# A change to a kernel

A Trainium2 kernel in Tile. Each change is traced through the code before it is run; then its result is given, and at the end why.

## The inputs

From the reference program:

~~~python
D_MODEL = 1024
BATCH = 1
SEQ = 1024
DEPTH = 1
N_HEADS = 8
HEAD_DIM = 64
ATTN_WIDTH = N_HEADS * HEAD_DIM
CONV_WIDTH = D_MODEL // 2
CONV_K = 3
FFN_CONV_K = 3
D_FF = 2816
Q_BLOCK = 128
N_MOD = 6
RMS_EPS = 1e-6
NEG_INF = -1e30
IN_SPLITS = [CONV_WIDTH, CONV_WIDTH, CONV_WIDTH,
             ATTN_WIDTH, ATTN_WIDTH, ATTN_WIDTH,
             N_HEADS,
             D_MODEL, D_MODEL]
IN_WIDTH = sum(IN_SPLITS)
IN_OFFSETS = list(np.cumsum(IN_SPLITS)[:-1])
kernel_name = "hybrid_shortconv_fox_convffn_adaln"
_drawn_inputs = setup_inputs
def setup_inputs(seed: int = 0) -> dict:
    key = jax.random.key(seed)
    ks = jax.random.split(key, 17)
    L = DEPTH
    def nrm(k, shape, s):
        return jax.random.normal(k, shape, jnp.float32) * s
    return {
        "x": nrm(ks[0], (BATCH, SEQ, D_MODEL), 1.0),
        "c": nrm(ks[1], (BATCH, D_MODEL), 1.0),
        "w_ada": nrm(ks[2], (L, D_MODEL, N_MOD * D_MODEL), 0.5 * D_MODEL ** -0.5),
        "b_ada": nrm(ks[3], (L, N_MOD * D_MODEL), 0.02),
        "norm1_g": 1.0 + nrm(ks[4], (L, D_MODEL), 0.02),
        "w_in": nrm(ks[5], (L, D_MODEL, IN_WIDTH), D_MODEL ** -0.5),
        "b_f": 3.0 + nrm(ks[6], (L, N_HEADS), 0.5),
        "conv_a_w": nrm(ks[7], (L, CONV_K, CONV_WIDTH), CONV_K ** -0.5),
        "q_norm_g": 1.0 + nrm(ks[8], (L, HEAD_DIM), 0.02),
        "k_norm_g": 1.0 + nrm(ks[9], (L, HEAD_DIM), 0.02),
        "w_branch_a": nrm(ks[10], (L, CONV_WIDTH, D_MODEL), CONV_WIDTH ** -0.5),
        "w_branch_b": nrm(ks[11], (L, ATTN_WIDTH, D_MODEL), ATTN_WIDTH ** -0.5),
        "w_out": nrm(ks[12], (L, D_MODEL, D_MODEL), D_MODEL ** -0.5),
        "norm2_g": 1.0 + nrm(ks[13], (L, D_MODEL), 0.02),
        "w_up": nrm(ks[14], (L, D_MODEL, 2 * D_FF), D_MODEL ** -0.5),
        "conv_ffn_w": nrm(ks[15], (L, FFN_CONV_K, 2 * D_FF), FFN_CONV_K ** -0.5),
        "w_down": nrm(ks[16], (L, D_FF, D_MODEL), D_FF ** -0.5),
    }
def setup_inputs(seed=0):
    import zlib
    import numpy as np
    out = dict(_drawn_inputs(seed))
    spreads = {}
    factors = {'norm1_g': 7.598,
     'b_f': 35.102,
     'q_norm_g': 64.0,
     'k_norm_g': 64.0,
     'norm2_g': 64.0,
     'w_branch_b': 3.641}
    for name, (base, spread) in spreads.items():
        noise = np.random.default_rng([zlib.crc32(name.encode()), seed]).standard_normal(out[name].shape)
        drawn = base * np.exp(spread * noise) if base else spread * noise
        out[name] = __import__('jax').numpy.asarray(drawn.astype(out[name].dtype))
    for name, factor in factors.items():
        out[name] = (out[name] * factor).astype(out[name].dtype)
    return out
~~~

## The kernel

This version passes the check below. Parts that the changes do not touch are left out, as marked.

~~~python
from contextlib import ExitStack
import concourse.bass as bass
import concourse.tile as tile
from concourse import mybir
from concourse.masks import make_identity
from concourse._compat import with_exitstack
F32 = mybir.dt.float32
F32R = mybir.dt.float32r
AF = mybir.ActivationFunctionType
ALU = mybir.AluOpType
AX = mybir.AxisListType
PSUM = bass.MemoryType.PSUM
DRAM = bass.MemoryType.DRAM
P = 128
S = 1024
D = 1024
NT = S // P
ND = D // P
NH = 8
HD = 64
CW = 512
DFF = 2816
NF = DFF // P
EPS = 1e-6
BIG = 1e30
O_CB, O_CC, O_CV, O_Q, O_K, O_V, O_GA, O_GB = 0, 512, 1024, 1536, 2048, 2560, 3080, 4104
@with_exitstack
def tile_hybrid_block(
# ... lines 29 to 43 left out
    norm2_g: bass.AP,
    w_up: bass.AP,
    conv_ffn_w: bass.AP,
    w_down: bass.AP,
    out: bass.AP,
):
    nc = tc.nc
    tensor, vector, scalar, gpsimd, sync = nc.tensor, nc.vector, nc.scalar, nc.gpsimd, nc.sync
    mm = tensor.matmul
    def f32(ap):
        return ap.bitcast(F32)
    cp = ctx.enter_context(tc.tile_pool(name="consts", bufs=1, side="left", reuse_waits="tile"))
    wp = ctx.enter_context(tc.tile_pool(name="weights", bufs=1, side="left", reuse_waits="tile"))
    dp = ctx.enter_context(tc.tile_pool(name="scratch", bufs=1, space=DRAM))
    def wfetch(src, n, m):
        ws = wp.tile([P, 1040], F32, tag="ws", name="ws", bufs=3)
        sync.dma_start(ws[:, : n * m].rearrange("p (n m) -> p n m", n=n), src)
        return ws, n, m
    def wsplit(fetched, eng=vector, pool=None):
        ws, n, m = fetched
        nb = 2 if pool is not None else 4
        wh = (pool or wp).tile([P, 1040], F32R, tag="wh", name="wh", bufs=nb)
        wl = (pool or wp).tile([P, 1040], F32R, tag="wl", name="wl", bufs=nb)
        scalar.activation(wh[:, : n * m], ws[:, : n * m], AF.Copy)
        eng.tensor_tensor(out=wl[:, : n * m], in0=ws[:, : n * m], in1=f32(wh[:, : n * m]), op=ALU.subtract)
        return tuple(t[:, : n * m].rearrange("p (n m) -> p n m", n=n) for t in (wh, wl))
    def wload(src, n, m):
        return wsplit(wfetch(src, n, m))
    def kview(w, c0, m):
        return w[:, c0 : c0 + m].rearrange("(k p) m -> p k m", p=P)
    def mac(acc, wh, wl, xh, xl, halves, start, stop):
        n = 512
        terms = ((wh, xh), (wh, xl), (wl, xh))
        for t, (w, xx) in enumerate(terms):
            for hf in halves:
                sl = slice(hf * n, hf * n + n)
                mm(acc[:, sl], w, xx[:, sl], start=start and t == 0, stop=stop and t == 2)
    ident = cp.tile([P, P], F32, name="ident")
    make_identity(nc, ident)
    ones = cp.tile([P, P], F32, name="ones")
    gpsimd.memset(ones, 1.0)
    upper = cp.tile([P, P], F32, name="upper")
    gpsimd.memset(upper, 1.0)
    gpsimd.affine_select(out=upper, in_=upper, pattern=[[1, P]], compare_op=ALU.is_ge, fill=0.0,
                         base=0, channel_multiplier=-1)
    tri = cp.tile([P, P], F32, name="tri")
    gpsimd.memset(tri, 0.0)
    gpsimd.affine_select(out=tri, in_=tri, pattern=[[-1, P]], compare_op=ALU.is_ge, fill=BIG,
                         base=0, channel_multiplier=1)
    epst = cp.tile([P, 1], F32, name="epst")
    gpsimd.memset(epst, EPS)
    mod = cp.tile([P, 48], F32, name="mod")
    a1 = cp.tile([P, ND], F32, name="a1")
    b1 = cp.tile([P, ND], F32, name="b1")
    a2 = cp.tile([P, ND], F32, name="a2")
    cT = cp.tile([P, ND], F32, name="cT")
    vT = cp.tile([P, 80], F32, name="vT")
    cwT = cp.tile([P, 3, 2 * NF], F32, name="cwT")
    qg = cp.tile([P, 1], F32, name="qg")
    kg = cp.tile([P, 1], F32, name="kg")
    bfb = cp.tile([P, NH], F32, name="bfb")
    ya_d = dp.tile([P, 2, 4, S], F32R, name="ya_d")
    q_d = dp.tile([2, 4, P, S], F32R, name="q_d")
    k_d = dp.tile([2, 4, P, S], F32R, name="k_d")
    v_d = dp.tile([S, NH, P], F32R, name="v_d")
    F_d = dp.tile([NH, NT, P], F32, name="F_d")
    g_d = dp.tile([2, ND, P, S], F32, name="g_d")
    yaw_d = dp.tile([ND, P, S], F32, name="yaw_d")
    psA = ExitStack()
    ps = psA.enter_context(tc.tile_pool(name="psA", bufs=1, space=PSUM, reuse_waits="tile"))
    hS = ExitStack()
    hp = hS.enter_context(tc.tile_pool(name="h", bufs=1, side="left", reuse_waits="tile"))
    hH = hp.tile([P, ND, S], F32R, name="hH")
    hL = hp.tile([P, ND, S], F32R, name="hL")
    def acc_tile(nm):
        return ps.tile([P, S], F32, tag="acc", name=nm, bufs=3)
    def aux_tile(nm):
        return ps.tile([P, 512], F32, tag="aux", name=nm, bufs=2)
    def newton_rsqrt(pool, v, n, nm, root_of=None):
        s = pool.tile([P, n], F32, tag="nr_s", name=nm + "s", bufs=2)
        y = pool.tile([P, n], F32, tag="nr_y", name=nm + "y", bufs=2)
        t = pool.tile([P, n], F32, tag="nr_t", name=nm + "t", bufs=2)
        r = pool.tile([P, n], F32, tag="nr_r", name=nm + "r", bufs=2)
        if root_of:
            scalar.activation(s, root_of[0], AF.Sqrt, scale=root_of[1], bias=epst)
        else:
            scalar.activation(s, v, AF.Sqrt)
        vector.reciprocal(y, s)
# ... lines 132 to 136 left out
    w0p = adaS.enter_context(tc.tile_pool(name="w0", bufs=1, side="right", reuse_waits="tile"))
    ap = adaS.enter_context(tc.tile_pool(name="ada", bufs=1, side="right", reuse_waits="tile"))
    headS = ExitStack()
    xp = headS.enter_context(tc.tile_pool(name="head", bufs=1, side="right", reuse_waits="tile"))
    def rows_in(srcs, nm):
        st = ap.tile([P, P], F32, tag="rows", name=nm, bufs=2)
        o = 0
        for s in srcs:
            scalar.dma_start(st[o : o + s.shape[0], :], s)
            o += s.shape[0]
        return st, o
    def rows_T(rows, nm):
        st, n = rows
        pt = aux_tile(nm + "p")
        tensor.transpose(pt[:, :n], st[:n, :], ident[:n, :n])
        return pt[:, :n]
    def rview(v):
        return v[0].rearrange("(n p) -> n p", p=P)
    def in_fetch(c0):
        return wfetch(kview(w_in[0], c0, P), 8, P)
    def in_tile(c0):
        return wsplit(in_fetch(c0))
    def ada_load(blocks, nm):
        wa = ap.tile([P, 2, 8, P], F32, tag="wa", name="wa" + nm, bufs=3)
        for i, b in enumerate(blocks):
            sync.dma_start(wa[:, i], kview(w_ada[0], b * P, P))
        return wa
    def ada_mul(wa, nm, ks=range(ND), acc=None):
        if acc is None:
            acc = ap.tile([P, 2, P], F32, tag="waacc", name="wc" + nm, bufs=2)
        for k in ks:
            if k == 0:
                vector.tensor_scalar(out=acc, in0=wa[:, :, 0, :], scalar1=cT[:, 0:1], scalar2=None, op0=ALU.mult)
                continue
            vector.scalar_tensor_tensor(out=acc, in0=wa[:, :, k, :], scalar=cT[:, k : k + 1], in1=acc,
                                        op0=ALU.mult, op1=ALU.add)
        return acc
    def ada_sum(acc, nm):
        pm = aux_tile("pm" + nm)
        for i in range(2):
            mm(pm[:, i : i + 1], acc[:, i, :], ones[:, 0:1], start=True, stop=True)
        return pm
# ... lines 179 to 184 left out
    def x_load(j, xt=None):
        if xt is None:
            xt = xp.tile([P, D], F32, tag="xt", name="xt", bufs=5)
        xts.append(xt)
        sync.dma_start(xt, x[0, j * P : (j + 1) * P, :])
    for j in range(5):
        x_load(j)
    x56 = ap.tile([P, 2, 8, P], F32, tag="wa", name="x56", bufs=3)
# ... lines 193 to 199 left out
    a1b = cp.tile([P, ND], F32, name="a1b")
    vector.scalar_tensor_tensor(out=a1b, in0=bada[:, 8:16], scalar=1.0, in1=n1g, op0=ALU.add, op1=ALU.mult)
    cols = lambda i: [o + i * P for o in (O_CC, O_CV, O_CB)]
    xhT = xp.tile([P, ND, S], F32, name="xhT")
    ms = xp.tile([P, NT], F32, name="ms")
    ms2 = xp.tile([P, NT], F32, name="ms2")
    junk = acc_tile("junk")
    was, wc, wf0, ws0 = {}, {}, [], []
    def x_square(j):
        scalar.activation(junk, xts[j], AF.Square, accum_out=ms[:, j : j + 1])
    def x_scale(j):
        js = slice(j, j + 1)
        vector.tensor_scalar(out=ms2[:, js], in0=ms[:, js], scalar1=1.0 / D, scalar2=EPS, op0=ALU.mult, op1=ALU.add)
        r = newton_rsqrt(xp, ms2[:, js], 1, "r1", root_of=(ms[:, js], 1.0 / D))
        gpsimd.tensor_scalar(out=xts[j], in0=xts[j], scalar1=r, scalar2=0.0, op0=ALU.mult, op1=ALU.add)
    def x_turn(j):
        for g in range(2):
            pt = aux_tile("xTp")
            for i in range(4):
                dd = 4 * g + i
                tensor.transpose(pt[:, i * P : (i + 1) * P], xts[j][:, dd * P : (dd + 1) * P], ident)
            dst = xhT[:, 4 * g : 4 * g + 4, j * P : (j + 1) * P]
            src = pt.rearrange("p (a b) -> p a b", a=4)
            if g == 0:
                vector.tensor_copy(dst, src)
            else:
                scalar.activation(dst, src, AF.Copy)
# ... lines 227 to 244 left out
    def h_mod(dd, pm):
        scalar.activation(b1[:, dd : dd + 1], pm[:, 0:1], AF.Identity, bias=bada[:, dd : dd + 1])
        scalar.activation(a1[:, dd : dd + 1], pm[:, 1:2], AF.Identity, scale=n1g[:, dd : dd + 1],
                          bias=a1b[:, dd : dd + 1])
    def h_tile(dd):
        a, b = a1[:, dd : dd + 1], b1[:, dd : dd + 1]
        hf = xp.tile([P, S], F32, tag="xt", name="hf", bufs=5)
        scalar.activation(hH[:, dd, :], xhT[:, dd, :], AF.Identity, scale=a, bias=b)
        gpsimd.tensor_scalar(out=hf, in0=xhT[:, dd, :], scalar1=a, scalar2=b, op0=ALU.mult, op1=ALU.add)
        gpsimd.tensor_tensor(out=hL[:, dd, :], in0=hf, in1=f32(hH[:, dd, :]),
                                                     op=ALU.subtract)
# ... lines 256 to 261 left out
        xh, xl = hH[:, dd, :], hL[:, dd, :]
# ... lines 263 to 276 left out
    def conv_tile(i, accs):
        cc, cv, cb = accs
        ccs = yp.tile([P, S], F32, tag="ccs", name="ccs", bufs=1)
        scalar.activation(ccs, cc, AF.Copy)
        p = yp.tile([P, S], F32, tag="p", name="p", bufs=1)
        vector.tensor_tensor(out=p, in0=cv, in1=ccs, op=ALU.mult)
        y = yp.tile([P, S], F32, tag="y", name="y", bufs=1)
        scalar.activation(y, p, AF.Copy, scale=caw[:, 2, i : i + 1])
# ... lines 285 to 287 left out
        ya = yp.tile([P, S], F32, tag="ya", name="ya", bufs=1)
        vector.tensor_tensor(out=ya, in0=cb, in1=y, op=ALU.mult)
        yh = yp.tile([P, S], F32R, tag="yh", name="yh", bufs=2)
        yl = yp.tile([P, S], F32R, tag="yl", name="yl", bufs=2)
# ... lines 292 to 296 left out
    yp = adaS.enter_context(tc.tile_pool(name="conv", bufs=1, side="right", reuse_waits="tile"))
    conv_tile(0, acc0)
    for nm, dst, src, f in (("rq", qg, q_norm_g, -0.125), ("rk", kg, k_norm_g, 1.0)):
        st = ap.tile([P, P], F32, tag="rows", name=nm, bufs=2)
        for r in range(2):
            sync.dma_start(st[0:1, r * HD : (r + 1) * HD], src)
        pt = aux_tile(nm + "p")
# ... lines 304 to 309 left out
    def mod_rest(b):
        pm = ada_sum(ada_mul(ada_load((b, b + 1), f"m{b}"), f"m{b}"), f"m{b}")
        vector.tensor_tensor(out=mod[:, b : b + 2], in0=pm[:, 0:2], in1=bada[:, b : b + 2], op=ALU.add)
    rest = list(range(16, 48, 2))
    for i in range(1, 4):
        accs = []
# ... lines 316 to 322 left out
        for _ in range(6):
            if rest:
                mod_rest(rest.pop(0))
    t8 = ap.tile([P, ND], F32, name="t8")
    vector.tensor_scalar(out=t8, in0=mod[:, 32:40], scalar1=1.0, scalar2=None, op0=ALU.add)
    vector.tensor_tensor(out=a2, in0=t8, in1=n2g, op=ALU.mult)
    g1, b2, g2 = mod[:, 16:24], mod[:, 24:32], mod[:, 40:48]
    adaS.close()
    bS = ExitStack()
    bp = bS.enter_context(tc.tile_pool(name="qkv", bufs=1, side="right", reuse_waits="tile"))
    def gate_tile(g, e, accs, pool, w=None):
        wh, wl = w or in_tile((O_GA, O_GB)[g] + e * P)
# ... lines 335 to 341 left out
        for hf in range(2):
            gs = pool.tile([P, 512], F32, tag="gs", name="gs", bufs=2)
# ... lines 344 to 350 left out
    def tok_pass(c0, width, evac, ngates=0):
# ... lines 352 to 356 left out
        late = []
        w1 = width // nsub
        for j in range(NT):
            if nsub == 1:
                acc = ps.tile([P, 512], F32, tag="acc", name="tokacc", bufs=3)
# ... lines 362 to 376 left out
        for _ in range(ngates):
# ... lines 378 to 381 left out
    def qk_evac(dst, gain):
        def f(j, outs):
            q = bp.tile([P, 512], F32, tag="q", name="q", bufs=2)
            scalar.activation(q, outs[0], AF.Copy)
            sq = bp.tile([P, 512], F32, tag="sq", name="sq", bufs=2)
            scalar.activation(sq, q, AF.Square)
            ss = bp.tile([P, NH], F32, tag="ss", name="ss", bufs=2)
            vector.tensor_reduce(out=ss, in_=sq.rearrange("p (h d) -> p h d", h=NH), op=ALU.add, axis=AX.X)
            v = bp.tile([P, NH], F32, tag="sv", name="sv", bufs=2)
            vector.tensor_scalar(out=v, in0=ss, scalar1=1.0 / HD, scalar2=EPS, op0=ALU.mult, op1=ALU.add)
            r = newton_rsqrt(bp, v, NH, "rq")
            qn = bp.tile([P, 512], F32, tag="qn", name="qn", bufs=3)
            vector.tensor_tensor(out=qn.rearrange("p (h d) -> p h d", h=NH), in0=q.rearrange("p (h d) -> p h d", h=NH),
                                 in1=r.unsqueeze(2).to_broadcast([P, NH, HD]), op=ALU.mult)
            def turn():
                pt = aux_tile("qT")
                for i in range(4):
                    tensor.transpose(pt[:, i * P : (i + 1) * P], qn[:, i * P : (i + 1) * P], ident)
                qh = bp.tile([P, 4, P], F32R, tag="qh", name="qh", bufs=2)
                ql = bp.tile([P, 4, P], F32R, tag="ql", name="ql", bufs=2)
                ptv = pt.rearrange("p (a b) -> p a b", a=4)
                scalar.activation(qh, ptv, AF.Copy, scale=gain)
                vector.scalar_tensor_tensor(out=ql, in0=ptv, scalar=gain, in1=f32(qh), op0=ALU.mult,
                                            op1=ALU.subtract)
                js = slice(j * P, (j + 1) * P)
                gpsimd.dma_start(f32(dst[0])[:, :, js].rearrange("a p t -> p a t"), f32(qh))
                gpsimd.dma_start(f32(dst[1])[:, :, js].rearrange("a p t -> p a t"), f32(ql))
            return turn
        return f
    zf = bp.tile([P, NT, NH], F32, name="zf")
    def v_evac(j, outs):
        vt = bp.tile([P, NH, 2, HD], F32R, tag="vt", name="vt", bufs=2)
        vs = bp.tile([P, 520], F32, tag="vs", name="vs", bufs=2)
        for i in range(2):
            scalar.activation(vs[:, 260 * i : 260 * i + 260], outs[i], AF.Copy)
        vv = vs[:, :512].rearrange("p (h d) -> p h d", h=NH)
        scalar.activation(vt[:, :, 0, :], vv, AF.Copy)
        vector.tensor_tensor(out=vt[:, :, 1, :], in0=vv, in1=f32(vt[:, :, 0, :]), op=ALU.subtract)
        vector.tensor_tensor(out=zf[:, j, :], in0=vs[:, 512:520], in1=bfb, op=ALU.add)
        gpsimd.dma_start(f32(v_d[j * P : (j + 1) * P]), f32(vt.rearrange("p h a d -> p h (a d)")))
        return lambda: None
    tok_pass(O_V, 520, v_evac)
    def small(nm):
        return bp.tile([P, NT * NH], F32, name=nm)
    z = zf.rearrange("p a b -> p (a b)")
    nz, u, w, lw, m, num, den, rd, lp, lf = (small(n) for n in "nz u w lw m num den rd lp lf".split())
    vector.tensor_scalar(out=nz, in0=z, scalar1=-1.0, scalar2=None, op0=ALU.mult)
    vector.tensor_tensor(out=nz, in0=nz, in1=z, op=ALU.min)
    scalar.activation(u, nz, AF.Exp)
    vector.tensor_scalar(out=w, in0=u, scalar1=1.0, scalar2=None, op0=ALU.add)
# ... lines 432 to 451 left out
    pF = aux_tile("pF")
    tensor.transpose(pF[:64, :P], Fs, ident)
    FT = bp.tile([64, P], F32, name="FT")
    vector.tensor_copy(FT, pF[:64, :P])
    for j in range(NT):
        gpsimd.dma_start(F_d[:, j, :], FT[8 * j : 8 * j + 8, :])
    tok_pass(O_K, 512, qk_evac(k_d, kg))
    tok_pass(O_Q, 512, qk_evac(q_d, qg), 2)
    bS.close()
    psA.close()
    ybS = ExitStack()
    ybp = ybS.enter_context(tc.tile_pool(name="yb", bufs=1, side="right", reuse_waits="tile"))
    yb = ybp.tile([P, 4, S], F32, name="yb")
    cS = ExitStack()
    yap = cS.enter_context(tc.tile_pool(name="ya0", bufs=1, side="right", reuse_waits="tile"))
    at = cS.enter_context(tc.tile_pool(name="attn", bufs=1, side="right", reuse_waits="tile"))
    pc = cS.enter_context(tc.tile_pool(name="psC", bufs=1, space=PSUM, reuse_waits="tile"))
    yaS = ExitStack()
    def gacc():
        return pc.tile([P, 512], F32, tag="gacc", name="gacc", bufs=3)
    def ya_load(pool, hf):
        t = pool.tile([P, 2, 4, 512], F32R, name=f"ya{hf}")
        sync.dma_start(f32(t), f32(ya_d)[:, :, :, hf * 512 : hf * 512 + 512])
        return t
    def fillers():
        def ya_units():
            for _ in range(2):
                for e in range(0, ND, 2):
                    yield lambda e=e: wfetch(kview(w_branch_a[0], e * P, 256), 4, 256)
        fetch = [lambda g=g, e=e: in_fetch((O_GA, O_GB)[g] + e * P) for g, e in gates] + list(ya_units())
        nxt = [wsplit(f()) for f in fetch[:1]]
        fetch = fetch[1:]
        def unit():
            u = nxt.pop(0)
            if fetch:
                nxt.append(wsplit(fetch.pop(0)()))
            return u
# ... lines 489 to 495 left out
        ya1 = ya_load(yaS.enter_context(tc.tile_pool(name="ya1", bufs=1, side="left", reuse_waits="tile")), 1)
        for hf, ya in enumerate((ya0, ya1)):
            for e in range(ND):
# ... lines 499 to 507 left out
                gs = at.tile([P, 512], F32, tag="gs", name="gs", bufs=2)
# ... lines 509 to 511 left out
    fill = fillers()
    def filler(n=1):
        for _ in range(n):
            next(fill, None)
    def attn_load(h):
        pr, r0 = h // 2, HD * (h % 2)
        qHL = at.tile([P, S], F32R, tag="qHL", name="qHL", bufs=2)
        kHH = at.tile([P, S], F32R, tag="kHH", name="kHH", bufs=2)
        kLL = at.tile([P, S], F32R, tag="kLL", name="kLL", bufs=1)
        vh = at.tile([P, NT, P], F32R, tag="vh", name="vh", bufs=2)
        G = at.tile([P, S], F32, tag="G", name="G", bufs=1)
# ... lines 523 to 532 left out
    def attn_scores(i, ld):
        qHL, kHH, kLL, vh, G = ld
        n = (i + 1) * P
        sp = pc.tile([P, S], F32, tag="sp", name="sp", bufs=1)
        for t, kk in enumerate((kHH, kLL)):
# ... lines 538 to 541 left out
        dmask = at.tile([P, P], F32, tag="dm", name="dm", bufs=2)
        gpsimd.tensor_tensor(out=dmask, in0=G[:, i * P : (i + 1) * P], in1=tri, op=ALU.add)
        L = at.tile([P, S], F32, tag="L", name="L", bufs=4)
        m0 = at.tile([P, 1], F32, tag="m0", name="m0", bufs=2)
        lo = i * P
# ... lines 547 to 549 left out
        if i:
            m1 = at.tile([P, 1], F32, tag="m1", name="m1", bufs=2)
            vector.tensor_tensor_reduce(out=L[:, :lo], in0=sp[:, :lo], in1=G[:, :lo], scale=1.0, scalar=3e38,
                                        op0=ALU.add, op1=ALU.min, accum_out=m1)
            mn = at.tile([P, 1], F32, tag="mn", name="mn", bufs=2)
            vector.tensor_tensor(out=mn, in0=m0, in1=m1, op=ALU.min)
        sm = at.tile([P, 1], F32, tag="sm", name="sm", bufs=2)
        scalar.activation(L[:, :n], L[:, :n], AF.Exp, scale=-1.0, bias=mn, accum_out=sm)
        rs = at.tile([P, 1], F32, tag="rs", name="rs", bufs=2)
# ... lines 559 to 561 left out
    def attn_turn(b, ip, Ps):
        pt = pc.tile([P, 2, 2, P], F32, tag="pt", name="pt", bufs=2)
        th = at.tile([P, 2, 2, P], F32R, tag="th", name="th", bufs=2)
        tl = at.tile([P, 2, 2, P], F32R, tag="tl", name="tl", bufs=2)
# ... lines 566 to 579 left out
        return th, tl
    def attn_pv(ot, b, ip, tt, vh):
        for t in range(2):
            for a in range(2):
                kt = 2 * b + 1 - a
                mm(ot, vh[:, kt, :], tt[t][:, a].rearrange("p e k -> p (e k)"),
                   start=b == ip and a == 0 and t == 0, stop=b == 0 and a == 1 and t == 1)
    NFILL = (3, 3, 3, 3)
# ... lines 588 to 596 left out
    for p, (h, ip) in enumerate(steps):
        nf = NFILL[ip]
# ... lines 599 to 607 left out
        ot = pc.tile([P, 256], F32, tag="ot", name="ot", bufs=1)
# ... lines 609 to 620 left out
        lowp = at.tile([HD, 256], F32, tag="lowp", name="lowp", bufs=1)
# ... lines 622 to 630 left out
    psD = ctx.enter_context(tc.tile_pool(name="psD", bufs=1, space=PSUM, reuse_waits="tile"))
    def acc4(nm):
        return psD.tile([P, S], F32, tag="acc", name=nm, bufs=4)
    mS = ExitStack()
    mp = mS.enter_context(tc.tile_pool(name="merged", bufs=1, side="left", reuse_waits="tile"))
    mH = mp.tile([P, ND, S], F32R, name="mH")
    mL = mp.tile([P, ND, S], F32R, name="mL")
    bp2 = ybS.enter_context(tc.tile_pool(name="branch", bufs=1, side="right", reuse_waits="tile"))
    ybH = bp2.tile([P, 4, S], F32R, name="ybH")
    ybL = bp2.tile([P, 4, S], F32R, name="ybL")
# ... lines 641 to 643 left out
    for e in range(ND):
# ... lines 645 to 647 left out
        for g in range(2):
            gt = bp2.tile([P, S], F32, tag="gt", name="gt", bufs=4)
            sync.dma_start(gt, g_d[g, e])
            scalar.activation(gt, gt, AF.Sigmoid)
            gts.append(gt)
        yw = bp2.tile([P, S], F32, tag="yw", name="yw", bufs=2)
        sync.dma_start(yw, yaw_d[e])
        gpsimd.tensor_tensor(out=gts[0], in0=yw, in1=gts[0], op=ALU.mult)
        acc = acc4("br")
        es = slice((e % 2) * P, (e % 2) * P + P)
        for k in range(4):
            mac(acc, wh[:, k, es], wl[:, k, es], ybH[:, k, :], ybL[:, k, :], (0, 1), k == 0, k == 3)
        vector.tensor_tensor(out=gts[1], in0=acc, in1=gts[1], op=ALU.mult)
        mf = gts[0]
        vector.tensor_tensor(out=mf, in0=gts[0], in1=gts[1], op=ALU.add)
        scalar.activation(mH[:, e], mf, AF.Copy)
        vector.tensor_tensor(out=mL[:, e], in0=mf, in1=f32(mH[:, e]), op=ALU.subtract)
    ybS.close()
    x1p = ctx.enter_context(tc.tile_pool(name="x1", bufs=1, side="right", reuse_waits="tile"))
    x1 = x1p.tile([P, ND, S], F32, name="x1")
    h2 = [None, None]
    h2[0] = [x1p.tile([P, ND, 512], F32R, name="h2" + a) for a in "HL"]
    eS = ExitStack()
    ep = eS.enter_context(tc.tile_pool(name="outproj", bufs=1, side="right", reuse_waits="tile"))
    sqs = [ep.tile([P, 512], F32, name="sqs0"), x1p.tile([P, 512], F32, name="sqs1")]
    hsl = [slice(0, 512), slice(512, 1024)]
    for e in range(ND):
        xb = ep.tile([P, S], F32, tag="xb", name="xb", bufs=2)
        for q in range(4):
            sync.dma_start(xb[32 * q : 32 * q + 32, :].rearrange("j (b i) -> j b i", i=32),
                           x[0, :, e * P + 32 * q : e * P + 32 * q + 32].rearrange("(b j) i -> j b i", j=32))
        vector.transpose(x1[:, e], xb)
    def mix_tile(e, w, halves):
        wh, wl = w
        acc = acc4("mix")
        for k in range(ND):
            mac(acc, wh[:, k, :], wl[:, k, :], mH[:, k, :], mL[:, k, :], halves, k == 0, k == ND - 1)
        sl = slice(512 * halves[0], 512 * halves[-1] + 512)
        vector.scalar_tensor_tensor(out=x1[:, e, sl], in0=acc[:, sl], scalar=g1[:, e : e + 1], in1=x1[:, e, sl],
                                    op0=ALU.mult, op1=ALU.add)
        for g in halves:
            if e == 0:
                scalar.activation(sqs[g], x1[:, e, hsl[g]], AF.Square)
            else:
                sq = ep.tile([P, 512], F32, tag="sq", name="sq", bufs=2)
                scalar.activation(sq, x1[:, e, hsl[g]], AF.Square)
                eng = vector if e == ND - 1 else gpsimd
                eng.tensor_tensor(out=sqs[g], in0=sqs[g], in1=sq, op=ALU.add)
    def norm2_sum(g):
        pst = acc4("st")
        for i in range(4):
            mm(pst[:, i : i + 1], sqs[g][:, i * P : (i + 1) * P], ones[:, 0:1], start=True, stop=True)
        v = x1p.tile([P, 4], F32, tag="v2", name="v2", bufs=2)
        vector.tensor_scalar(out=v, in0=pst[:, 0:4], scalar1=1.0 / D, scalar2=EPS, op0=ALU.mult, op1=ALU.add)
        return newton_rsqrt(x1p, v, 4, "r2")
    def norm2_spread(r):
        pb = acc4("pb")
        for i in range(4):
            dg = x1p.tile([P, P], F32, tag="diag", name="dg2", bufs=2)
            vector.tensor_scalar(out=dg, in0=ident, scalar1=r[:, i : i + 1], scalar2=None, op0=ALU.mult)
            mm(pb[:, i * P : (i + 1) * P], ones, dg, start=True, stop=True)
        rb = x1p.tile([P, 512], F32, tag="rb", name="rb", bufs=2)
        scalar.activation(rb, pb[:, :512], AF.Copy)
        return rb
    def make_h2(g, rb, tmp):
        for e in range(ND):
            xh = tmp("xh2")
            vector.tensor_tensor(out=xh, in0=x1[:, e, hsl[g]], in1=rb, op=ALU.mult)
            a, b = a2[:, e : e + 1], b2[:, e : e + 1]
            scalar.activation(h2[g][0][:, e], xh, AF.Identity, scale=a, bias=b)
            hf = tmp("hf2")
            gpsimd.tensor_scalar(out=hf, in0=xh, scalar1=a, scalar2=b, op0=ALU.mult, op1=ALU.add)
            vector.tensor_tensor(out=h2[g][1][:, e], in0=hf, in1=f32(h2[g][0][:, e]), op=ALU.subtract)
    wmix = {e: wload(kview(w_out[0], e * P, P), 8, P) for e in range(4)}
    for e in range(4):
        mix_tile(e, wmix[e], (0, 1))
    wmix = {e: wload(kview(w_out[0], e * P, P), 8, P) for e in range(4, ND)}
    for e in range(4, ND):
        mix_tile(e, wmix[e], (0,))
    mix_tile(4, wmix[4], (1,))
    r0 = norm2_sum(0)
    mix_tile(5, wmix[5], (1,))
    rb0 = norm2_spread(r0)
    make_h2(0, rb0, lambda nm: ep.tile([P, 512], F32, tag=nm, name=nm, bufs=2))
    mix_tile(6, wmix[6], (1,))
    mix_tile(7, wmix[7], (1,))
    eS.close()
    mS.close()
    fp = ctx.enter_context(tc.tile_pool(name="ffn", bufs=1, side="left", reuse_waits="tile"))
    h2[1] = [fp.tile([P, ND, 512], F32R, name="h2" + a + "1") for a in "HL"]
    def up_tile(n):
        return n, wload(kview(w_up[0], n * P, P), 8, P), acc4("up")
    def up_mm(u, halves):
        n, (wh, wl), acc = u
        for k in range(ND):
            for t, (w, a) in enumerate(((wh, 0), (wh, 1), (wl, 0))):
                for hf in halves:
                    mm(acc[:, hf * 512 : hf * 512 + 512], w[:, k, :], h2[hf][a][:, k, :],
                       start=k == 0 and t == 0, stop=k == ND - 1 and t == 2)
    def up_conv(up):
        n, _, acc = up
        u = fp.tile([P, S], F32, tag="u", name="u", bufs=3)
        scalar.activation(u, acc, AF.Copy, scale=cwT[:, 2, n : n + 1])
        for s in (1, 2):
            vector.scalar_tensor_tensor(out=u[:, s:], in0=acc[:, : S - s], scalar=cwT[:, 2 - s, n : n + 1],
                                        in1=u[:, s:], op0=ALU.mult, op1=ALU.add)
        return u
    def ff_finish(ups):
        gt, vl = (up_conv(u) for u in ups)
        scalar.activation(gt, gt, AF.Silu)
        vector.tensor_tensor(out=gt, in0=gt, in1=vl, op=ALU.mult)
        fh = fp.tile([P, S], F32R, tag="fh", name="fh", bufs=5)
        fl = fp.tile([P, S], F32R, tag="fl", name="fl", bufs=5)
        scalar.activation(fh, gt, AF.Copy)
        vector.tensor_tensor(out=fl, in0=gt, in1=f32(fh), op=ALU.subtract)
        return fh, fl
    def ff_tile(f):
        ups = [up_tile(f), up_tile(NF + f)]
        for u in ups:
            up_mm(u, (0, 1))
        return ff_finish(ups)
    def down(f0, ffs, last):
        nf = len(ffs)
        for e in range(ND):
            if e % 2 == 0:
                wh, wl = wload(w_down[0, f0 * P : (f0 + nf) * P, e * P : e * P + 256]
                               .rearrange("(k p) m -> p k m", p=P), nf, 256)
            es = slice((e % 2) * P, (e % 2) * P + P)
            acc = acc4("dn")
            for k, (fh, fl) in enumerate(ffs):
                mac(acc, wh[:, k, es], wl[:, k, es], fh, fl, (0, 1), k == 0, k == nf - 1)
            vector.scalar_tensor_tensor(out=x1[:, e], in0=acc, scalar=g2[:, e : e + 1], in1=x1[:, e],
                                        op0=ALU.mult, op1=ALU.add)
            if last:
                pt = acc4("ot")
                for j in range(NT):
                    tensor.transpose(pt[:, j * P : (j + 1) * P], x1[:, e, j * P : (j + 1) * P], ident)
                ot = fp.tile([P, S], F32, tag="u", name="ot", bufs=3)
                scalar.activation(ot, pt, AF.Copy)
                sync.dma_start(out[0, :, e * P : (e + 1) * P].rearrange("(j p) d -> p j d", p=P),
                               ot.rearrange("p (j d) -> p j d", j=NT))
    first = [up_tile(n) for n in (0, NF, 1, NF + 1)]
    up_mm(first[0], (0,))
    r1 = norm2_sum(1)
    up_mm(first[1], (0,))
    rb1 = norm2_spread(r1)
    make_h2(1, rb1, lambda nm: fp.tile([P, 512], F32, tag="u", name=nm, bufs=3))
    up_mm(first[2], (0,))
    up_mm(first[3], (0,))
    for u in first:
        up_mm(u, (1,))
    ready = [ff_finish(first[0:2]), ff_finish(first[2:4])]
    groups = [4, 4, 4, 4, 3, 3]
    f0, pend = 0, None
    for gi, gn in enumerate(groups):
        ffs = []
        for i in range(gn):
            ffs.append(ready.pop(0) if ready else ff_tile(f0 + i))
            if i == 0 and pend:
                down(*pend, False)
        pend = (f0, ffs)
        f0 += gn
    down(*pend, True)
_INS = ['x', 'c', 'w_ada', 'b_ada', 'norm1_g', 'w_in', 'b_f', 'conv_a_w', 'q_norm_g', 'k_norm_g',
        'w_branch_a', 'w_branch_b', 'w_out', 'norm2_g', 'w_up', 'conv_ffn_w', 'w_down']
_OUTS = [((1, 1024, 1024), 'float32')]
def kernel(**inputs):
# ... lines 815 to 818 left out
    from concourse.bass_utils import run_bass_kernel_spmd as _run
    nc = _bacc.Bacc("TRN2", target_bir_lowering=False, num_devices=1)
    arrays, args = {}, []
    for name in _INS:
        a = _np.ascontiguousarray(inputs[name])
        arrays[f"in_{name}_dram"] = a
        args.append(nc.dram_tensor(f"in_{name}_dram", a.shape, _mybir.dt.from_np(a.dtype), kind="ExternalInput").ap())
    for i, (shape, dtype) in enumerate(_OUTS):
        dt = _mybir.dt.from_np(_np.dtype(dtype))
        args.append(nc.dram_tensor(f"out_{i}_dram", shape, dt, kind="ExternalOutput").ap())
    with _tile.TileContext(nc) as tc:
# ... lines 830 to 833 left out
~~~

## The check

Each version is built for the chip and then run in the instruction-level simulator with its race detector on. The run must end, and the outputs must be finite and agree with the reference within bounds. A version can fail by a data race, a semaphore race, a deadlock, NaN or inf, wrong values, a read of memory that it has not written, or a refusal by the build. The simulator fills memory that was never written with NaN and refuses most reads of bytes that still belong to an earlier tile. Tile gives a tile its slot at its first write; tiles of one tag take their slots in the order in which the code first writes them, while other ready work may be reordered; a deadlock over slots is found when the kernel is built.

## Change 1, to the kernel above

~~~diff
--- before.py
+++ after.py
@@ -53,7 +53,8 @@
     def f32(ap):
         return ap.bitcast(F32)
     cp = ctx.enter_context(tc.tile_pool(name="consts", bufs=1, side="left", reuse_waits="tile"))
-    wp = ctx.enter_context(tc.tile_pool(name="weights", bufs=1, side="left", reuse_waits="tile"))
+    wS = ExitStack()
+    wp = wS.enter_context(tc.tile_pool(name="weights", bufs=1, side="left", reuse_waits="tile"))
     dp = ctx.enter_context(tc.tile_pool(name="scratch", bufs=1, space=DRAM))
     def wfetch(src, n, m):
         ws = wp.tile([P, 1040], F32, tag="ws", name="ws", bufs=3)
@@ -82,14 +83,6 @@
     make_identity(nc, ident)
     ones = cp.tile([P, P], F32, name="ones")
     gpsimd.memset(ones, 1.0)
-    upper = cp.tile([P, P], F32, name="upper")
-    gpsimd.memset(upper, 1.0)
-    gpsimd.affine_select(out=upper, in_=upper, pattern=[[1, P]], compare_op=ALU.is_ge, fill=0.0,
-                         base=0, channel_multiplier=-1)
-    tri = cp.tile([P, P], F32, name="tri")
-    gpsimd.memset(tri, 0.0)
-    gpsimd.affine_select(out=tri, in_=tri, pattern=[[-1, P]], compare_op=ALU.is_ge, fill=BIG,
-                         base=0, channel_multiplier=1)
     epst = cp.tile([P, 1], F32, name="epst")
     gpsimd.memset(epst, EPS)
     mod = cp.tile([P, 48], F32, name="mod")
@@ -109,6 +102,8 @@
     F_d = dp.tile([NH, NT, P], F32, name="F_d")
     g_d = dp.tile([2, ND, P, S], F32, name="g_d")
     yaw_d = dp.tile([ND, P, S], F32, name="yaw_d")
+    x1_d = dp.tile([ND, P, S], F32, name="x1_d")
+    ff_d = dp.tile([NF, P, S], F32, name="ff_d")
     psA = ExitStack()
     ps = psA.enter_context(tc.tile_pool(name="psA", bufs=1, space=PSUM, reuse_waits="tile"))
     hS = ExitStack()
@@ -408,6 +403,10 @@
                 gpsimd.dma_start(f32(dst[1])[:, :, js].rearrange("a p t -> p a t"), f32(ql))
             return turn
         return f
+    upper = bp.tile([P, P], F32, name="upper")
+    gpsimd.memset(upper, 1.0)
+    gpsimd.affine_select(out=upper, in_=upper, pattern=[[1, P]], compare_op=ALU.is_ge, fill=0.0,
+                         base=0, channel_multiplier=-1)
     zf = bp.tile([P, NT, NH], F32, name="zf")
     def v_evac(j, outs):
         vt = bp.tile([P, NH, 2, HD], F32R, tag="vt", name="vt", bufs=2)
@@ -466,6 +465,10 @@
     yap = cS.enter_context(tc.tile_pool(name="ya0", bufs=1, side="right", reuse_waits="tile"))
     at = cS.enter_context(tc.tile_pool(name="attn", bufs=1, side="right", reuse_waits="tile"))
     pc = cS.enter_context(tc.tile_pool(name="psC", bufs=1, space=PSUM, reuse_waits="tile"))
+    tri = at.tile([P, P], F32, name="tri")
+    gpsimd.memset(tri, 0.0)
+    gpsimd.affine_select(out=tri, in_=tri, pattern=[[-1, P]], compare_op=ALU.is_ge, fill=BIG,
+                         base=0, channel_multiplier=1)
     yaS = ExitStack()
     def gacc():
         return pc.tile([P, 512], F32, tag="gacc", name="gacc", bufs=3)
@@ -663,10 +666,15 @@
         scalar.activation(mH[:, e], mf, AF.Copy)
         vector.tensor_tensor(out=mL[:, e], in0=mf, in1=f32(mH[:, e]), op=ALU.subtract)
     ybS.close()
-    x1p = ctx.enter_context(tc.tile_pool(name="x1", bufs=1, side="right", reuse_waits="tile"))
+    NK = ND // 2
+    def operand(pool, nm):
+        return [pool.tile([P, NK, 512], F32R, name=nm + a) for a in "HL"]
+    upS = ExitStack()
+    h0p = upS.enter_context(tc.tile_pool(name="h20", bufs=1, side="right", reuse_waits="tile"))
+    B11, B21 = operand(h0p, "B11"), operand(h0p, "B21")
+    xS = ExitStack()
+    x1p = xS.enter_context(tc.tile_pool(name="x1", bufs=1, side="right", reuse_waits="tile"))
     x1 = x1p.tile([P, ND, S], F32, name="x1")
-    h2 = [None, None]
-    h2[0] = [x1p.tile([P, ND, 512], F32R, name="h2" + a) for a in "HL"]
     eS = ExitStack()
     ep = eS.enter_context(tc.tile_pool(name="outproj", bufs=1, side="right", reuse_waits="tile"))
     sqs = [ep.tile([P, 512], F32, name="sqs0"), x1p.tile([P, 512], F32, name="sqs1")]
@@ -685,6 +693,7 @@
         sl = slice(512 * halves[0], 512 * halves[-1] + 512)
         vector.scalar_tensor_tensor(out=x1[:, e, sl], in0=acc[:, sl], scalar=g1[:, e : e + 1], in1=x1[:, e, sl],
                                     op0=ALU.mult, op1=ALU.add)
+        sync.dma_start(x1_d[e, :, sl], x1[:, e, sl])
         for g in halves:
             if e == 0:
                 scalar.activation(sqs[g], x1[:, e, hsl[g]], AF.Square)
@@ -706,18 +715,18 @@
             dg = x1p.tile([P, P], F32, tag="diag", name="dg2", bufs=2)
             vector.tensor_scalar(out=dg, in0=ident, scalar1=r[:, i : i + 1], scalar2=None, op0=ALU.mult)
             mm(pb[:, i * P : (i + 1) * P], ones, dg, start=True, stop=True)
-        rb = x1p.tile([P, 512], F32, tag="rb", name="rb", bufs=2)
+        rb = x1p.tile([P, 512], F32, tag="rb", name="rb", bufs=1)
         scalar.activation(rb, pb[:, :512], AF.Copy)
         return rb
-    def make_h2(g, rb, tmp):
-        for e in range(ND):
-            xh = tmp("xh2")
-            vector.tensor_tensor(out=xh, in0=x1[:, e, hsl[g]], in1=rb, op=ALU.mult)
-            a, b = a2[:, e : e + 1], b2[:, e : e + 1]
-            scalar.activation(h2[g][0][:, e], xh, AF.Identity, scale=a, bias=b)
-            hf = tmp("hf2")
-            gpsimd.tensor_scalar(out=hf, in0=xh, scalar1=a, scalar2=b, op0=ALU.mult, op1=ALU.add)
-            vector.tensor_tensor(out=h2[g][1][:, e], in0=hf, in1=f32(h2[g][0][:, e]), op=ALU.subtract)
+    def make_h2(e, g, rb):
+        t = x1[:, e, hsl[g]]
+        vector.tensor_tensor(out=t, in0=t, in1=rb, op=ALU.mult)
+        gpsimd.tensor_scalar(out=t, in0=t, scalar1=a2[:, e : e + 1], scalar2=b2[:, e : e + 1], op0=ALU.mult,
+                             op1=ALU.add)
+        return t
+    def split(dst, kk, src, eng=vector):
+        scalar.activation(dst[0][:, kk], src, AF.Copy)
+        eng.tensor_tensor(out=dst[1][:, kk], in0=src, in1=f32(dst[0][:, kk]), op=ALU.subtract)
     wmix = {e: wload(kview(w_out[0], e * P, P), 8, P) for e in range(4)}
     for e in range(4):
         mix_tile(e, wmix[e], (0, 1))
@@ -728,86 +737,167 @@
     r0 = norm2_sum(0)
     mix_tile(5, wmix[5], (1,))
     rb0 = norm2_spread(r0)
-    make_h2(0, rb0, lambda nm: ep.tile([P, 512], F32, tag=nm, name=nm, bufs=2))
+    for e in range(ND):
+        split((B11, B21)[e // NK], e % NK, make_h2(e, 0, rb0))
     mix_tile(6, wmix[6], (1,))
     mix_tile(7, wmix[7], (1,))
     eS.close()
     mS.close()
-    fp = ctx.enter_context(tc.tile_pool(name="ffn", bufs=1, side="left", reuse_waits="tile"))
-    h2[1] = [fp.tile([P, ND, 512], F32R, name="h2" + a + "1") for a in "HL"]
-    def up_tile(n):
-        return n, wload(kview(w_up[0], n * P, P), 8, P), acc4("up")
-    def up_mm(u, halves):
-        n, (wh, wl), acc = u
-        for k in range(ND):
-            for t, (w, a) in enumerate(((wh, 0), (wh, 1), (wl, 0))):
-                for hf in halves:
-                    mm(acc[:, hf * 512 : hf * 512 + 512], w[:, k, :], h2[hf][a][:, k, :],
-                       start=k == 0 and t == 0, stop=k == ND - 1 and t == 2)
-    def up_conv(up):
-        n, _, acc = up
-        u = fp.tile([P, S], F32, tag="u", name="u", bufs=3)
+    fp = upS.enter_context(tc.tile_pool(name="ffn", bufs=1, side="left", reuse_waits="tile"))
+    T2, T3, T1, T4, B22 = (operand(fp, nm) for nm in "T2 T3 T1 T4 B22".split())
+    def prod(bank, w, k0, b):
+        for kk in range(NK):
+            for t, (i, j) in enumerate(((0, 0), (0, 1), (1, 0))):
+                mm(bank, w[i][:, k0 + kk, :], b[j][:, kk, :], start=kk == 0 and t == 0,
+                   stop=kk == NK - 1 and t == 2)
+    def up_fetch(n):
+        return wfetch(kview(w_up[0], n * P, P), 8, P)
+    def up_first(f):
+        raw = up_fetch(f)
+        x = wsplit(raw)
+        g = acc4("upg")
+        prod(g[:, 512:], x, 0, B11)
+        s1 = fp.tile([P, 512], F32, tag="s1", name="s1", bufs=3)
+        scalar.activation(s1, g[:, 512:], AF.Copy)
+        return f, raw[0], x, g, s1
+    def up_second(u):
+        f, raw, x, g, s1 = u
+        prod(g[:, :512], x, NK, B21)
+        vector.tensor_tensor(out=g[:, :512], in0=g[:, :512], in1=s1, op=ALU.add)
+    def up_sums(f, gr=None):
+        if gr is None:
+            gr = up_fetch(f)[0]
+        vr = up_fetch(NF + f)[0]
+        H = NK * P
+        A11, A12, A21, A22 = gr[:, :H], gr[:, H : 2 * H], vr[:, :H], vr[:, H : 2 * H]
+        s23 = up.tile([P, 2 * H], F32, tag="s23", name="s23", bufs=1)
+        s14 = up.tile([P, 2 * H], F32, tag="s14", name="s14", bufs=1)
+        S2, S3, S1, S4 = s23[:, :H], s23[:, H:], s14[:, :H], s14[:, H:]
+        tt = gpsimd.tensor_tensor
+        tt(out=S3, in0=A11, in1=A21, op=ALU.subtract)
+        tt(out=S2, in0=A22, in1=S3, op=ALU.subtract)
+        tt(out=S1, in0=A21, in1=A22, op=ALU.add)
+        tt(out=S4, in0=A12, in1=S2, op=ALU.subtract)
+        return wsplit((s23, 8, P)), wsplit((s14, 8, P)), wsplit((A22, NK, P), gpsimd)
+    def up_rest(u, second=False):
+        f, raw, x, g, s1 = u
+        x23, x14, x22 = up_sums(f, raw if second else None)
+        v = acc4("upv")
+        tt = vector.tensor_tensor
+        lo, hi = slice(0, 512), slice(512, 1024)
+        prod(v[:, lo], x23, 0, T2)
+        U2, U3, U4 = (up.tile([P, 512], F32, tag=nm, name=nm, bufs=1) for nm in ("U2", "U3", "U4"))
+        tt(out=U2, in0=v[:, lo], in1=s1, op=ALU.add)
+        if second:
+            up_second(u)
+        prod(v[:, hi], x23, NK, T3)
+        tt(out=U3, in0=v[:, hi], in1=U2, op=ALU.add)
+        prod(v[:, lo], x14, 0, T1)
+        tt(out=U4, in0=v[:, lo], in1=U2, op=ALU.add)
+        tt(out=v[:, hi], in0=v[:, lo], in1=U3, op=ALU.add)
+        prod(g[:, hi], x14, NK, B22)
+        tt(out=g[:, hi], in0=g[:, hi], in1=U4, op=ALU.add)
+        prod(v[:, lo], x22, 0, T4)
+        tt(out=v[:, lo], in0=v[:, lo], in1=U3, op=ALU.add)
+        gt, vl = up_conv(f, g), up_conv(NF + f, v)
+        scalar.activation(gt, gt, AF.Silu)
+        vector.tensor_tensor(out=gt, in0=gt, in1=vl, op=ALU.mult)
+        sync.dma_start(ff_d[f], gt)
+    def up_conv(n, acc):
+        u = up.tile([P, S], F32, tag="u", name="u", bufs=4)
         scalar.activation(u, acc, AF.Copy, scale=cwT[:, 2, n : n + 1])
         for s in (1, 2):
             vector.scalar_tensor_tensor(out=u[:, s:], in0=acc[:, : S - s], scalar=cwT[:, 2 - s, n : n + 1],
                                         in1=u[:, s:], op0=ALU.mult, op1=ALU.add)
         return u
-    def ff_finish(ups):
-        gt, vl = (up_conv(u) for u in ups)
-        scalar.activation(gt, gt, AF.Silu)
-        vector.tensor_tensor(out=gt, in0=gt, in1=vl, op=ALU.mult)
-        fh = fp.tile([P, S], F32R, tag="fh", name="fh", bufs=5)
-        fl = fp.tile([P, S], F32R, tag="fl", name="fl", bufs=5)
-        scalar.activation(fh, gt, AF.Copy)
-        vector.tensor_tensor(out=fl, in0=gt, in1=f32(fh), op=ALU.subtract)
-        return fh, fl
-    def ff_tile(f):
-        ups = [up_tile(f), up_tile(NF + f)]
-        for u in ups:
-            up_mm(u, (0, 1))
-        return ff_finish(ups)
-    def down(f0, ffs, last):
-        nf = len(ffs)
-        for e in range(ND):
-            if e % 2 == 0:
-                wh, wl = wload(w_down[0, f0 * P : (f0 + nf) * P, e * P : e * P + 256]
-                               .rearrange("(k p) m -> p k m", p=P), nf, 256)
-            es = slice((e % 2) * P, (e % 2) * P + P)
-            acc = acc4("dn")
-            for k, (fh, fl) in enumerate(ffs):
-                mac(acc, wh[:, k, es], wl[:, k, es], fh, fl, (0, 1), k == 0, k == nf - 1)
-            vector.scalar_tensor_tensor(out=x1[:, e], in0=acc, scalar=g2[:, e : e + 1], in1=x1[:, e],
+    u0, u1 = up_first(0), None
+    r1 = norm2_sum(1)
+    u1 = up_first(1)
+    rb1 = norm2_spread(r1)
+    up_second(u0)
+    up_second(u1)
+    for kk in range(NK):
+        b12, b22 = make_h2(kk, 1, rb1), make_h2(kk + NK, 1, rb1)
+        b11, b21 = x1[:, kk, hsl[0]], x1[:, kk + NK, hsl[0]]
+        t2 = fp.tile([P, 512], F32, tag="t2", name="t2", bufs=2)
+        vector.tensor_tensor(out=b11, in0=b12, in1=b11, op=ALU.subtract)
+        vector.tensor_tensor(out=t2, in0=b22, in1=b11, op=ALU.subtract)
+        split(T2, kk, t2)
+        gpsimd.tensor_tensor(out=b12, in0=b22, in1=b12, op=ALU.subtract)
+        gpsimd.tensor_tensor(out=b21, in0=b21, in1=t2, op=ALU.subtract)
+    for dst, o, g in ((T3, 0, 1), (T1, 0, 0), (T4, NK, 0), (B22, NK, 1)):
+        for kk in range(NK):
+            split(dst, kk, x1[:, o + kk, hsl[g]])
+    xS.close()
+    up = upS.enter_context(tc.tile_pool(name="up", bufs=1, side="right", reuse_waits="tile"))
+    up_rest(u0)
+    up_rest(u1)
+    for f in range(2, NF):
+        up_rest(up_first(f), True)
+    upS.close()
+    wS.close()
+    gp = ctx.enter_context(tc.tile_pool(name="ff", bufs=1, side="left", reuse_waits="tile"))
+    op = ctx.enter_context(tc.tile_pool(name="down", bufs=1, side="right", reuse_waits="tile"))
+    slots = [[gp.tile([P, S], F32R, name=f"ff{a}{i}") for a in "HL"] for i in range(NF)]
+    order = list(range(6, NF)) + list(range(6))
+    ffs = [slots[i] for i in order]
+    def down_fetch(src, n, m):
+        ws, wh, wl = (op.tile([P, 512], dt, tag=nm, name=nm, bufs=3)
+                      for nm, dt in (("dws", F32), ("dwh", F32R), ("dwl", F32R)))
+        w = n * m
+        sync.dma_start(ws[:, :w].rearrange("p (n m) -> p n m", n=n), src)
+        scalar.activation(wh[:, :w], ws[:, :w], AF.Copy)
+        vector.tensor_tensor(out=wl[:, :w], in0=ws[:, :w], in1=f32(wh[:, :w]), op=ALU.subtract)
+        return tuple(t[:, :w].rearrange("p (n m) -> p n m", n=n) for t in (wh, wl))
+    def ff_in(k):
+        h, l = ffs[k]
+        sync.dma_start(f32(l), ff_d[k])
+        scalar.activation(h, f32(l), AF.Copy)
+        vector.tensor_tensor(out=l, in0=f32(l), in1=f32(h), op=ALU.subtract)
+    def out_add(e, acc):
+        xt = op.tile([P, S], F32, tag="xt", name="xt", bufs=1)
+        sync.dma_start(xt, x1_d[e])
+        for hs in hsl if e == ND - 1 else (slice(0, S),):
+            vector.scalar_tensor_tensor(out=xt[:, hs], in0=acc[:, hs], scalar=g2[:, e : e + 1], in1=xt[:, hs],
                                         op0=ALU.mult, op1=ALU.add)
-            if last:
-                pt = acc4("ot")
-                for j in range(NT):
-                    tensor.transpose(pt[:, j * P : (j + 1) * P], x1[:, e, j * P : (j + 1) * P], ident)
-                ot = fp.tile([P, S], F32, tag="u", name="ot", bufs=3)
-                scalar.activation(ot, pt, AF.Copy)
-                sync.dma_start(out[0, :, e * P : (e + 1) * P].rearrange("(j p) d -> p j d", p=P),
-                               ot.rearrange("p (j d) -> p j d", j=NT))
-    first = [up_tile(n) for n in (0, NF, 1, NF + 1)]
-    up_mm(first[0], (0,))
-    r1 = norm2_sum(1)
-    up_mm(first[1], (0,))
-    rb1 = norm2_spread(r1)
-    make_h2(1, rb1, lambda nm: fp.tile([P, 512], F32, tag="u", name=nm, bufs=3))
-    up_mm(first[2], (0,))
-    up_mm(first[3], (0,))
-    for u in first:
-        up_mm(u, (1,))
-    ready = [ff_finish(first[0:2]), ff_finish(first[2:4])]
-    groups = [4, 4, 4, 4, 3, 3]
-    f0, pend = 0, None
-    for gi, gn in enumerate(groups):
-        ffs = []
-        for i in range(gn):
-            ffs.append(ready.pop(0) if ready else ff_tile(f0 + i))
-            if i == 0 and pend:
-                down(*pend, False)
-        pend = (f0, ffs)
-        f0 += gn
-    down(*pend, True)
+        return e, xt, acc
+    def out_turn(e, xt, pt):
+        ot = op.tile([P, S], F32, tag="ot", name="ot", bufs=1)
+        n = NT // 2 if e == ND - 1 else NT
+        for j0 in range(0, NT, n):
+            sl = slice(j0 * P, (j0 + n) * P)
+            for j in range(j0, j0 + n):
+                tensor.transpose(pt[:, j * P : (j + 1) * P], xt[:, j * P : (j + 1) * P], ident)
+            scalar.activation(ot[:, sl], pt[:, sl], AF.Copy)
+            sync.dma_start(out[0, sl, e * P : (e + 1) * P].rearrange("(j p) d -> p j d", p=P),
+                           ot[:, sl].rearrange("p (j d) -> p j d", j=n))
+    E0 = 3
+    accs = [acc4("dn") for _ in range(E0)]
+    for k in range(NF):
+        ff_in(k)
+        wh, wl = down_fetch(w_down[0, k * P : (k + 1) * P, : E0 * P].rearrange("p (n m) -> p n m", n=E0), E0, P)
+        for e in range(E0):
+            mac(accs[e], wh[:, e, :], wl[:, e, :], ffs[k][0], ffs[k][1], (0, 1), k == 0, k == NF - 1)
+    late = [out_add(e, accs[e]) for e in range(1)]
+    done = list(range(1, E0))
+    for e in range(E0, ND):
+        acc = acc4("dn")
+        for k0 in range(0, NF, 4):
+            n = min(4, NF - k0)
+            w = down_fetch(w_down[0, k0 * P : (k0 + n) * P, e * P : (e + 1) * P]
+                           .rearrange("(k p) m -> p k m", p=P), n, P)
+            lastk = k0 + n == NF
+            for hv in ((0,), (1,)) if lastk and e == ND - 1 else ((0, 1),):
+                for k in range(n):
+                    mac(acc, w[0][:, k, :], w[1][:, k, :], *ffs[k0 + k], hv, k0 + k == 0, k0 + k == NF - 1)
+            if late:
+                out_turn(*late.pop(0))
+                if done:
+                    d = done.pop(0)
+                    late.append(out_add(d, accs[d]))
+        late.append(out_add(e, acc))
+    while late:
+        out_turn(*late.pop(0))
 _INS = ['x', 'c', 'w_ada', 'b_ada', 'norm1_g', 'w_in', 'b_f', 'conv_a_w', 'q_norm_g', 'k_norm_g',
         'w_branch_a', 'w_branch_b', 'w_out', 'norm2_g', 'w_up', 'conv_ffn_w', 'w_down']
 _OUTS = [((1, 1024, 1024), 'float32')]
~~~

### Trace

1. The diff in order.
- `wp` moves from `ctx` to a new `wS`.
- `upper` and `tri` leave `cp`; `upper` goes to `bp`, `tri` to `at`.
- DRAM scratch `x1_d`, `ff_d` is added.
- `h0p` (B11, B21) and `x1p` in `xS` replace the old x1 pool; `h2` goes.
- `mix_tile` adds a DMA of x1 to `x1_d`; tag `rb` drops to one slot.
- `make_h2` now works in place on `x1`; `split` is new.
- The up projection becomes a seven-product scheme with pools `fp`, `up`, PSUM tag `acc`, and results to `ff_d`.
- The down projection moves to pools `gp`, `op`, with three accumulators over all k, then one at a time.

2. Moved constants. `tri` is filled by `gpsimd.memset(tri, 0.0)` and the select before `attn_scores` reads it in `dmask`. `upper` is filled in `bp` before `tok_pass(O_V, ...)`. Its reader is among lines left out, so an earlier use cannot be excluded. Space moves 512 bytes from `cp` into each phase, so the peaks there do not rise.

3. Pool nesting. Left: `cp`, `wp`, then `mp`, closed by `mS.close()`, then `fp`. Right: `h0p`, `x1p`, `ep`; `eS` closes, later `xS`, then `up` opens on `h0p`. `upS.close()` closes `up`, `fp`, `h0p`; then `wS.close()`. Each side stays last-in first-out.

4. Space while `fp` and `x1p` coexist, in bytes per partition, small tiles rounded up to 32.
- `cp`: 512+512+32+192+128+320+544+32+32+32+32 = 2368.
- `wp`: 11 × 4160 = 45760.
- `fp`: five operands × 16384 = 81920, `s1` 6144, `t2` 4096: 92160.
- `h0p`: 32768.
- `x1p`: 32768 + 2048 + 1024 (`diag`) + 2048 (`rb`) + about 320 small = 38208.

Sum 211264. The Trainium skill gives about 208 KiB usable on trn2, so about 1,600 remain. The old constants and second `rb` (3072) would have exceeded it. Constants in omitted lines could add a little, but `vT` with 80 columns covers bada 48, n1g 8, n2g 8 and caw 12.

5. Other phases. The out-projection phase holds `cp` 2368, `wp` 45760, merged 65536, `h0p` 32768, `x1p` 38208 and `ep` 14336: 198976. The down phase: `gp` 22 × 2 × 4096 = 180224, `op` 18432 + 8192 = 26624, with `cp` 209216, about 3,600 free.

6. Does the in-place `make_h2` lose x1? Before it, `sync.dma_start(x1_d[e, :, sl], x1[:, e, sl])` reads the finished half, and the square reads it too. Half 0 is mixed for all e before `norm2_sum(0)`; half 1 before `norm2_sum(1)`. Tile orders the later write behind both reads. All eight `x1_d[e]` get both halves: e 0–3 in one DMA, e 4–7 in two.

7. Algebra of the operands. `b11 = b12 - b11` gives T1; `t2 = b22 - T1` gives T2; `b12 = b22 - b12` gives T3; `b21 = b21 - t2` gives minus T4 of Winograd's form. The final loop reads (o=0,g=1) as T3, (0,0) as T1, (NK,0) as T4, (NK,1) as B22: right places. Does `b12` change before T1 reads it? No, its line follows, and b22 is never altered.

8. Weights: S3 = A11−A21, S2 = A22−S3, S1 = A21+A22, S4 = A12−S2. `s23` holds S2 at k 0–3 and S3 at 4–7; `s14` holds S1, S4. Products: lo = S2·T2, U2 = that + s1; hi = S3·T3, U3; lo = S1·T1, U4; `v[:, hi]` = P5 + U3 = C22. Then g hi = S4·B22 + U4 = C12, v lo = A22·T4' + U3 = C21 with the sign carried in T4', g lo = A12·B21 + s1 = C11. All four quadrants are right.

9. PSUM legality. Every `tt` has one PSUM input (`v` or `g`) and one SBUF input (`s1`, U's), with fp32 output. GpSimd reads only SBUF, such as x1, gr, vr and s23. Each `prod` fills one 512-column bank and starts with its own start flag, which the PSUM page says clears only that bank's bits, so the other half is untouched. Reuse of `v[:, lo]` follows its readers by tile dependencies.

10. PSUM slots: first writes are g0, st, g1, pb, v0. Would v0 be handed g0, still needed by `up_rest(u0)`? The old code's order was f0, st, f1, pb, f2, f3 with f0 and f1 still live. It built, and a free slot is likely taken rather than a fixed rotation. st and pb are free; v0, v1 take them. From f=2 each iteration needs two of four.

11. SBUF slots. `wh` with four: x, x23, x14, x22 for f=2 fill exactly four, and `up_second` reads x before the next f. For u0, u1 both x's are done before `up_rest`. `ws` with three: gr is held across `up_sums`, vr takes a second; A22 is read from vr by the third split. `s1` with three holds u0, u1, f. Single-slot U2, U3, U4, s23, s14 are consumed inside each iteration. `rb` with one: rb1 waits for the half 0 loop, which waits on nothing later.

12. Does the up result reach down? `ff_d[f]` is written for f = 0, 1, then 2..21: all 22. `ff_in(k)` loads `f32(l)`, makes h, then subtracts in place into `l` as F32R; equal element sizes and the same addresses, and `tensor_tensor` has no two-port mode in which halves would overlap. `order` has 16 + 6 = 22 distinct slots.

13. Down loop. Three accs, k 0..21: start at k 0, stop at 21; weights 3×128 = 384 ≤ 512. Then e=3 takes the fourth slot; group 0 turns 0 and adds 1; group 1 turns 1 and adds 2; group 2 turns 2. After six groups (the last n=2), `out_add(3)`. e=4 uses a freed slot and turns 3 in its group 0. e=7: the last group runs half 0 then half 1, no restart; the final `while` turns 7. Does one `xt` slot deadlock? Each `out_add` follows the previous `out_turn`, so no cycle. The transpose into `pt=acc` comes after `out_add` reads it; it needs no accumulation.

14. Output: `out[0, sl, ...]` with n=8, or two pieces of 4 for e=7, covers every token and column. xt = acc·g2 + x1 matches the removed expression.

15. Accuracy. The extra sums in fp32 add a few rounding errors, with the same three terms in each product. Magnitudes near 64 scale both sides. The check's bounds are not printed, so this stays the open risk.

16. Weighing. No certain fault appears. The riskiest new access is the fp/x1p overlap with about 1,600 bytes to spare, closed by the sum in step 4 and `bufs=1` on `rb`; next is rounding. The forecast is a pass.

Verdict before the run: it passes the check (chance of passing: 87 in 100).

### Result

The version passed the check.

## Why change 1 passed

A near version deadlocked:

~~~text
DeadlockException: Deadlock detected!
Tile xt_11595 (needed by I-11596, InstDMACopy from kernel.py::858) is waiting for a slot of tag 'xt' (without tag= or offset=, a tile's tag is its name) of pool 'down' (bufs=1); all of that tag's slots are held by xt_11549.
Tile ot_11583 (needed by I-11585, InstMatmult from kernel.py::870) is waiting for a slot of tag 'acc' of pool 'psD' (bufs=4); all of that tag's slots are held by dn_10820, dn_10821, dn_10822, dn_11552.
[cut]
~~~

From that version to this one (the hunks that bear on the fault; 3 others are left out):

~~~diff
--- before.py
+++ after.py
@@ -860,7 +861,6 @@
             vector.scalar_tensor_tensor(out=xt[:, hs], in0=acc[:, hs], scalar=g2[:, e : e + 1], in1=xt[:, hs],
                                         op0=ALU.mult, op1=ALU.add)
-        return e, xt
-    def out_turn(e, xt):
-        pt = acc4("ot")
+        return e, xt, acc
+    def out_turn(e, xt, pt):
         ot = op.tile([P, S], F32, tag="ot", name="ot", bufs=1)
         n = NT // 2 if e == ND - 1 else NT
@@ -872,13 +872,14 @@
             sync.dma_start(out[0, sl, e * P : (e + 1) * P].rearrange("(j p) d -> p j d", p=P),
                            ot[:, sl].rearrange("p (j d) -> p j d", j=n))
-    accs = [acc4("dn") for _ in range(4)]
+    E0 = 3
+    accs = [acc4("dn") for _ in range(E0)]
     for k in range(NF):
         ff_in(k)
-        wh, wl = down_fetch(w_down[0, k * P : (k + 1) * P, :512].rearrange("p (n m) -> p n m", n=4), 4, P)
-        for e in range(4):
+        wh, wl = down_fetch(w_down[0, k * P : (k + 1) * P, : E0 * P].rearrange("p (n m) -> p n m", n=E0), E0, P)
+        for e in range(E0):
             mac(accs[e], wh[:, e, :], wl[:, e, :], ffs[k][0], ffs[k][1], (0, 1), k == 0, k == NF - 1)
     late = [out_add(e, accs[e]) for e in range(1)]
-    done = list(range(1, 4))
-    for e in range(4, ND):
+    done = list(range(1, E0))
+    for e in range(E0, ND):
         acc = acc4("dn")
         for k0 in range(0, NF, 4):
~~~

The easiest place to break was the slot traffic of the down projection. `xt` has `bufs=1` and `acc` has `bufs=4`.

In the near version `accs` held four `dn` tiles, the loop's e=4 accumulator took the slot that e=0 gave up after its `out_add`, and `out_turn` asked for one more, `pt = acc4("ot")`. The message shows `ot_11583`, needed by a matmul instruction, waiting while `dn_10820`, `dn_10821`, `dn_10822` and `dn_11552` hold every `acc` slot. By the code these are e=1, 2, 3, created one after another in `accs`, and the new e=4. The first three are released only after their `out_add`, which needs `xt`. The new `xt_11595`, that of e=1, waits for `xt_11549`, that of e=0, which is released only by the transposes that need `ot_11583`. That closes the cycle.

The passing version breaks it at `return e, xt, acc` and `def out_turn(e, xt, pt)`. The transposes overwrite the accumulator that `out_add` has already read, so no further slot is requested. `E0 = 3` leaves the fourth slot for the accumulator of e=3. `out_turn(0)` can therefore run, release `xt` and let `out_add(1)` start.

The deciding rule, that a tile waits at its first write for a slot of its tag, comes from the check's text, and the message shows it at work.

On a chip. No chip run of this version is shown, and a pass in the simulator leaves that open.

The trace in hindsight. The forecast was right. Step 13 decided it: e=3 takes the fourth slot, and the transposes go into `pt=acc`. No step's conclusion is false here. Step 9's "Every `tt`" holds only for the `tt` of VectorE; the `tt` of `up_sums` is GpSimd's and has two SBUF inputs, as that step's next sentence allows.

Step 13's reason is thin. "Each `out_add` follows the previous `out_turn`" also held in the near version, which deadlocked. What closes the question is that `out_turn` requests no `acc` slot; the step used `pt=acc` only for read order. Step 16 ranked the space overlap and rounding above this.

The byte sums recount: 211264 used and about 1,600 left in the phase of step 4, 198976 and 209216 in the two others that the trace counts. Step 2 on `upper` and step 4 on `vT` rested on left-out lines; step 10 inferred slot choice from the passing code. The result settles these and the rounding doubt of step 15 for this check.

To carry over. When a change keeps several accumulators live and evacuates them through a single-slot tile, list who holds each slot at every new first write, and check that releasing the single slot does not itself require a slot from the full tag.
